# A change to a kernel

A Trainium2 kernel in Tile. Each change is traced through the code before it is run; then its result is given, and at the end why.

## The inputs

From the reference program:

~~~python
D_MODEL = 1024
BATCH = 1
SEQ = 1024
DEPTH = 1
DEC_BATCH = 8
DEC_SEQ = 1
PAST_LEN = 8192
PAGE_SIZE = 128
EXPAND = 2
D_INNER = EXPAND * D_MODEL
HEAD_DIM = 64
N_HEADS = D_INNER // HEAD_DIM
N_GROUPS = 8
HEADS_PER_GROUP = N_HEADS // N_GROUPS
D_STATE = 128
CONV_WIDTH = 4
CONV_DIM = D_INNER + 2 * N_GROUPS * D_STATE
CHUNK = 128
POOL_DIM = D_MODEL
POOL_WINDOWS = (2, 4, 8, 16)
N_POOL_GROUPS = len(POOL_WINDOWS)
POOL_GROUP_DIM = POOL_DIM // N_POOL_GROUPS
POOL_BUF = max(POOL_WINDOWS) - 1
D_FF = -(-8 * D_MODEL // (3 * 256)) * 256
IN_WIDTHS = (D_INNER, CONV_DIM, N_HEADS, POOL_DIM, D_MODEL, D_MODEL)
IN_DIM = sum(IN_WIDTHS)
EPS = 1e-6
kernel_name = 'hybrid_ssd_pool_gated_decoder_step'
_drawn_inputs = setup_inputs
def setup_inputs(seed: int = 0) -> dict:
    key = jax.random.key(seed)
    ks = jax.random.split(key, 24)
    f32 = jnp.float32
    nrm = lambda k, s, sc: jax.random.normal(k, s, f32) * sc
    gain = lambda k, n: 1.0 + nrm(k, (DEPTH, n), 0.05)
    dt0 = jnp.exp(jax.random.uniform(ks[10], (DEPTH, N_HEADS), f32, np.log(1e-3), np.log(1e-1)))
    return {
        'x_prompt': nrm(ks[0], (BATCH, SEQ, D_MODEL), 1.0),
        'x_sample': nrm(ks[1], (DEC_BATCH, DEC_SEQ, D_MODEL), 1.0),
        'state_conv': nrm(ks[2], (DEPTH, DEC_BATCH, CONV_WIDTH - 1, CONV_DIM), 1.0),
        'state_ssm': nrm(ks[3], (DEPTH, DEC_BATCH, N_HEADS, HEAD_DIM, D_STATE), 0.1),
        'state_pool': nrm(ks[4], (DEPTH, DEC_BATCH, POOL_BUF, POOL_DIM), 1.0),
        'norm_mix_pre': gain(ks[5], D_MODEL),
        'norm_mix_post': gain(ks[6], D_MODEL),
        'norm_ffn_pre': gain(ks[7], D_MODEL),
        'norm_ffn_post': gain(ks[8], D_MODEL),
        'w_in': nrm(ks[9], (DEPTH, D_MODEL, IN_DIM), D_MODEL ** -0.5),
        'conv_w': nrm(ks[11], (DEPTH, CONV_WIDTH, CONV_DIM), CONV_WIDTH ** -0.5),
        'conv_b': nrm(ks[12], (DEPTH, CONV_DIM), 0.01),
        'dt_bias': dt0 + jnp.log(-jnp.expm1(-dt0)),
        'a_log': jnp.log(jax.random.uniform(ks[13], (DEPTH, N_HEADS), f32, 1.0, 16.0)),
        'd_skip': 1.0 + nrm(ks[14], (DEPTH, N_HEADS), 0.1),
        'ssm_norm': gain(ks[15], D_INNER),
        'w_pool_group': nrm(ks[16], (DEPTH, N_POOL_GROUPS, POOL_GROUP_DIM, POOL_GROUP_DIM), POOL_GROUP_DIM ** -0.5),
        'pool_scale': 1.0 + nrm(ks[17], (DEPTH, POOL_DIM), 0.1),
        'w_branch_a': nrm(ks[18], (DEPTH, D_INNER, D_MODEL), D_INNER ** -0.5),
        'w_branch_b': nrm(ks[19], (DEPTH, POOL_DIM, D_MODEL), POOL_DIM ** -0.5),
        'w_out': nrm(ks[20], (DEPTH, D_MODEL, D_MODEL), D_MODEL ** -0.5),
        'w_ffn_in': nrm(ks[21], (DEPTH, D_MODEL, 2 * D_FF), D_MODEL ** -0.5),
        'w_ffn_out': nrm(ks[22], (DEPTH, D_FF, D_MODEL), D_FF ** -0.5),
    }
def setup_inputs(seed=0):
    import zlib
    import numpy as np
    out = dict(_drawn_inputs(seed))
    spreads = {}
    factors = {'conv_b': 3.791}
    for name, (base, spread) in spreads.items():
        noise = np.random.default_rng([zlib.crc32(name.encode()), seed]).standard_normal(out[name].shape)
        drawn = base * np.exp(spread * noise) if base else spread * noise
        out[name] = __import__('jax').numpy.asarray(drawn.astype(out[name].dtype))
    for name, factor in factors.items():
        out[name] = (out[name] * factor).astype(out[name].dtype)
    return out
~~~

## The kernel

This version passes the check below. Parts that the changes do not touch are left out, as marked.

~~~python
from contextlib import ExitStack
import concourse.bass as bass
import concourse.tile as tile
from concourse import mybir
from concourse.masks import make_identity
from concourse._compat import with_exitstack
F32 = mybir.dt.float32
F32R = mybir.dt.float32r
AF = mybir.ActivationFunctionType
ALU = mybir.AluOpType
AX = mybir.AxisListType
PSUM = bass.MemoryType.PSUM
DRAM = bass.MemoryType.DRAM
P = 128
SEQ = 1024
NS = 8
T = SEQ + NS
W = T // 3
KT = 8
TH = [slice(i * W, (i + 1) * W) for i in range(3)]
G = 8
# ... lines 22 to 24 left out
UW = 1060
CW = 1056
# ... lines 27 to 30 left out
LTH = (slice(0, 384), slice(384, 768), slice(768, T))
LTOK = (0, 128, 136)
NR = 36
WOUT = [(tuple(range(8)), (4, 5, 6, 7)), ((7, 6, 5, 4, 0, 1, 2, 3), ())]
Q = T // 4
QS = [slice(i * Q, (i + 1) * Q) for i in range(4)]
TOKQ = (0, 128, 130)
FILL = 4
UNITS = [u for i in range(FILL, NFF) for u in [(i, (0, 1))] + [(i - FILL, (1,))] * (i < 2 * FILL)]
PRODS = (("pj", "B11"), ("Sy", "B21"), ("pj", "T2"), ("T", "T1"), ("Sy", "B22"), ("pj", "T3"), ("pj", "T4"))
AHEAD = 4
PN0 = (1, 2, 3, 4, 5, 6, 8, 8, 10, 11, 11, 11)
PN1 = (0, 1, 4, 6, 6, 8, 9, 11, 13, 14)
XE = ((0, 0, 1, 1, 0, 0, 1, 1), (0, 0, 1, 1, 1, 0, 1, 1))
XA = ((1, 1, 1, 1), (0, 1, 1, 1))
FFE = (0, 0, 0, 0, 0, 0, 0, 0)
WSQ = (0, 1, 0, 0)
MIDS = (4, 6, 7)
# ... lines 49 to 59 stand in the diff
PP_GSSM, PP_PSC, PP_CB, PP_CW, PP_D = 32, 48, 56, 88, 216
NPP = 232
WZ, WX, WB, WC, WU, WGA, WGB = 0, 16, 32, 40, 48, 56, 64
def schedule(main, side, at, extra=(), run=None):
    for n, _ in enumerate(main):
        for i, m in enumerate(extra):
            if m == n:
                run(i)
        for _ in range(at.count(n)):
            next(side, None)
    for _ in side:
        pass
def interleave(main, side, steps):
    for _ in main:
        for _ in range(steps if side is not None else 0):
            if next(side, StopIteration) is StopIteration:
                side = None
                break
    if side is not None:
# ... lines 79 to 85 stand in the diff
    sync, act, dve, pool, pe = nc.sync, nc.scalar, nc.vector, nc.gpsimd, nc.tensor
    const = ctx.enter_context(tc.tile_pool(name="const", bufs=1))
    rp = ctx.enter_context(tc.tile_pool(name="rp", bufs=NR))
    wp = ctx.enter_context(tc.tile_pool(name="wp", bufs=2))
    dram = ctx.enter_context(tc.tile_pool(name="scr", bufs=1, space=DRAM))
    ps_ctx = ExitStack()
    ps = [ps_ctx.enter_context(tc.tile_pool(name="ps", bufs=2, space=PSUM))]
    xp_ctx = ExitStack()
    xp = xp_ctx.enter_context(tc.tile_pool(name="xp", bufs=4))
    def row(n=T, dt=F32, name="row"):
        return rp.tile([P, n], dt, name=name, tag="R")
    def bank(tag):
        return ps[0].tile([P, 512], F32, name=tag, tag=tag, bufs={"pj": 4, "T": 2, "S": 1, "y": 1}[tag])
    def dbank():
        return ps[0].tile([P, 1024], F32, name="dj", tag="dj", bufs=3)
# ... lines 101 to 107 stand in the diff
        for blk in range(4):
            want(("in", WU + blk), wi[WU + blk], eng=pool if blk == 1 else dve)
        want(("pool", 0), wpool[0], 512)
        for n, name in enumerate(PAIRS):
            for i in range(2):
# ... lines 113 to 129 stand in the diff
                    want(("wo", i, ob), wo[ob], eng=pool if i else dve, rows_=ob in kept)
        for j in range(FILL):
            for i in range(2):
                want(("ff", j, i), wfi[j, i], eng=dve if FFE[2 * j + i] else pool)
        for j, _ in UNITS:
            for i in range(2):
                want(("fr", j, i), wfi[j, i], raw="big" if i else "wr")
        for s in range(len(SLICES)):
            for i in range(2 if s == 0 else 4):
                want(("fo", s, i), wff[i] if s == 0 else wfo[s - 1, i], rows_=s == len(SLICES) - 1)
    stage = {"raw": [], "split": {}, "nd": 0, "ns": 0, "nu": 0}
    def w_dma():
        i = stage["nd"]
        if i < len(plan):
            _, src, n, _, _, kind = plan[i]
            if kind == "big":
                raw = big(n, "wu")
            elif kind == "xp":
                raw = xp.tile([P, T], F32, name="wu", tag="x")[:, :n]
            else:
                raw = wp.tile([P, n], F32, name="wr", tag="wr", bufs=2)
            sync.dma_start(out=raw, in_=src)
            stage["raw"].append(raw)
            stage["nd"] += 1
    def w_split():
        i = stage["ns"]
        if i < len(plan) and plan[i][5] is None:
            _, _, n, eng, rows_, _ = plan[i]
            raw = stage["raw"].pop(0)
            if rows_:
                wh, wl = row(n, F32R, "wh"), row(n, F32R, "wl")
            else:
                wh = wp.tile([P, n], F32R, name="wh", tag="wh", bufs=2)
                wl = wp.tile([P, n], F32R, name="wl", tag="wl", bufs=2)
# ... lines 164 to 168 left out
    def load_w(*key):
        i = stage["nu"]
        assert plan[i][0] == key, (plan[i][0], key)
        if stage["ns"] <= i:
            w_split()
        stage["nu"] += 1
        w_split()
        return stage["split"].pop(i)
# ... lines 177 to 216 left out
    def pcol(base, i):
        return ppt[:, base + i:base + i + 1]
    def mm3(out, wh, wl, xh, xl, start, stop):
        pe.matmul(out, wh, xh, start=start, stop=False)
        pe.matmul(out, wh, xl, start=False, stop=False)
        return pe.matmul(out, wl, xh, start=False, stop=stop)
    def sum_cols(bk, src, toks=TOK, c0=0):
        for i, off in enumerate(toks):
            pe.matmul(bk[:, c0 + i:c0 + i + 1], src[:, off:off + P], ones[:, 0:1], start=True, stop=True)
    def rstd_diag(bk, scale, epst, n=3):
# ... lines 227 to 242 left out
    def rstd_spread(dgs, toks=TOK, fence=None):
        ob = bank("T")
        for i, off in enumerate(toks):
            lo = toks[1] + P - off if i == 2 else 0
# ... lines 247 to 252 left out
    xh = [None] * KT
    xl = [None] * KT
# ... lines 255 to 268 left out
    def in_scale(th, rB):
        los = []
        sl = TH[th]
        for k in range(KT):
# ... lines 273 to 278 left out
            hi = act.copy(out=xh[k][:, sl], in_=x_rows[k][:, sl])
            lo = dve.tensor_tensor(out=xl[k][:, sl], in0=x_rows[k][:, sl], in1=xh[k][:, sl], op=ALU.subtract)
# ... lines 281 to 284 left out
    def in_units(wts, th, mids=()):
        pts = [bank("pj")[:, :W] for _ in wts]
        for k in range(KT):
            bs = slice(k * P, (k + 1) * P)
# ... lines 289 to 294 left out
    def in_unit(wt, th):
        return in_units([wt], th)[0]
    def load_in(blk):
        return load_w("in", blk)
    s_yb = dram.tile([KT, P, T], F32, name="s_yb")
# ... lines 300 to 302 left out
    def pool_proj(gi, first=False):
        us = [row(UW, name="U") for _ in range(2)]
        for U in us:
# ... lines 306 to 310 left out
        def evac(kb, th, pt):
            act.copy(out=us[kb][:, 16 + th * W:16 + (th + 1) * W], in_=pt)
        if first:
# ... lines 314 to 318 left out
            hi = in_scale(0, rB)
            with tc.issue_after(hi):
                ws.append(load_in(WU + 2 * gi + 1))
            for th in range(3):
# ... lines 323 to 325 left out
                pts = in_units(ws, th, {} if th == 2 else {MIDS[0]: lambda: dg.extend(in_rstd(nxt[th])),
# ... lines 327 to 336 left out
    def pool_group(gi, us):
        w = 2 << gi
        ds = []
        for kb in range(2):
            blk = 2 * gi + kb
            U = us[kb]
# ... lines 343 to 352 left out
            while st < w:
                lo = 16 - (w - 2 * st)
# ... lines 355 to 380 left out
    def pool_mix(gi, dh, dl, wts=None):
        wh, wl = wts or load_w("pool", gi)
        for ob in range(2):
            blk = 2 * gi + ob
            yb = row(name="yb")
            for th in range(3):
                pt = dbank() if gi else bank("pj")
                for k in range(2):
                    bs = slice(k * 256 + ob * P, k * 256 + ob * P + P)
# ... lines 390 to 409 left out
        pt = bank(("y", "S", "y")[th])
# ... lines 411 to 415 left out
        return act.copy(out=d4[:, TH[th]], in_=pt[:, :W]).ins
    def dt_phase(cp):
        pd = bank("T")
        for c in range(9):
            cs = slice(c * P, (c + 1) * P) if c < 8 else slice(T - P, T)
            pe.matmul(pd[:, c * 32:(c + 1) * 32], d4[:, cs], id4, start=True, stop=True)
        x3 = row(288, name="dx")
# ... lines 423 to 447 left out
    def dt_phase2(an):
# ... lines 449 to 451 left out
        b1 = bank("T")
        pe.matmul(b1[:, 0:256], tri, dta[:, 0:256], start=True, stop=True)
        pe.matmul(b1[:, 256:512], stri, dta[:, 0:256], start=True, stop=True)
        b2 = bank("T")
        pe.matmul(b2[:, 0:256], ones, dta[:, 0:256], start=True, stop=True)
        acf = acT.rearrange("p c h -> p (c h)")
        act.copy(out=acf, in_=b1[:, 0:256])
# ... lines 459 to 462 left out
        b3 = bank("T")
        pe.transpose(b3[:, 0:P], acf[:, 0:P], ident)
        pe.transpose(b3[:, P:2 * P], acf[:, P:2 * P], ident)
        ar = row(256, name="ar")
        dve.tensor_copy(out=ar, in_=b3[:, 0:256])
        sync.dma_start(out=s_ac.rearrange("(a c) h i -> (c h) a i", a=2), in_=ar.rearrange("p (a i) -> p a i", a=2))
        ea = row(256, name="ea")
        act.activation(out=ea, in_=b3[:, 0:256], func=AF.Exp)
# ... lines 471 to 477 left out
        b4 = bank("T")
        for q_ in range(2):
            for r2 in range(2):
                i = q_ * 2 + r2
                pe.transpose(b4[:16, i * P:(i + 1) * P], dsc[:, q_, r2, :], ident)
        dr = row(32, name="dr")
        drv = dr[:16].rearrange("p (i b) -> p i b", i=4)
        dve.tensor_copy(out=drv, in_=b4[:16].rearrange("p (i t) -> p i t", i=4)[:, :, P - NS:])
        sync.dma_start(out=s_dt.rearrange("q r (h b) -> h (q r) b", b=NS), in_=drv)
# ... lines 487 to 493 stand in the diff
    def t_sums():
        for k in range(4):
            eng = pool if k % 2 else dve
            a, b, c, d = (x_rows[i][:, sl] for i in (k, 4 + k) for sl in (lo_, hi_))
            eng.tensor_tensor(out=d, in0=d, in1=b, op=ALU.subtract)
            eng.tensor_tensor(out=b, in0=b, in1=a, op=ALU.subtract)
            eng.tensor_tensor(out=a, in0=a, in1=d, op=ALU.add)
            eng.tensor_tensor(out=c, in0=c, in1=a, op=ALU.subtract)
    def t_split():
        for k in range(4):
            if k % 2 == 0:
                t2.append((row(dt=F32R, name="t2h"), row(dt=F32R, name="t2l")))
            h, l = (r_[:, k % 2 * H:k % 2 * H + H] for r_ in t2[k // 2])
            act.copy(out=h, in_=x_rows[k][:, lo_])
            dve.tensor_tensor(out=l, in0=x_rows[k][:, lo_], in1=h, op=ALU.subtract)
        for k in range(4):
            h, l = row(dt=F32R, name="t43h"), row(dt=F32R, name="t43l")
            act.copy(out=h, in_=x_rows[4 + k])
            dve.tensor_tensor(out=l, in0=x_rows[4 + k], in1=h, op=ALU.subtract)
# ... lines 513 to 529 stand in the diff
        if name in ("T3", "T4"):
            return tuple(r_[:, hi_ if name == "T3" else lo_] for r_ in t43[k])
# ... lines 532 to 537 stand in the diff
    ring1 = []
    raw1 = {}
    def prep1(i):
        name, pi = items1[i]
        a_, b_ = slice(0, 512), slice(512, 1024)
        if name == "m":
            raw1["m"] = (load_raw("pr", "m", pi),) * 3
        elif pi == 0:
            g_, u_ = load_raw("pr", name, 0), load_raw("pr", name, 1)
            s_ = xp.tile([P, T], F32, name="ws", tag="x")
            raw1[name] = (g_, u_, s_)
            pool.tensor_tensor(out=s_[:, a_], in0=u_[:, a_], in1=u_[:, b_], op=ALU.add)
            pool.tensor_tensor(out=s_[:, b_], in0=s_[:, a_], in1=g_[:, a_], op=ALU.subtract)
        g_, u_, s_ = raw1[name]
        s_ = s_[:, :1024] if name != "m" else s_
        if name == "m":
            del raw1[name]
        elif pi == 1:
            pool.tensor_tensor(out=u_[:, a_], in0=g_[:, a_], in1=u_[:, a_], op=ALU.subtract)
        elif pi == 2:
            pool.tensor_tensor(out=s_[:, b_], in0=g_[:, b_], in1=s_[:, b_], op=ALU.subtract)
        elif pi == 6:
            del raw1[name]
        src = g_[:, a_] if name == "m" else (g_, s_, g_, u_, s_, u_, s_)[pi][:, (a_, b_, b_, a_, a_, b_, b_)[pi]]
        n_ = ("wh", "wl")[i % 2]
        w = wp.tile([P, 1024], F32R, name=n_, tag=n_, bufs=2)
        act.copy(out=w[:, a_], in_=src)
        dve.tensor_tensor(out=w[:, b_], in0=src, in1=w[:, a_], op=ALU.subtract)
        ring1.append(w)
# ... lines 567 to 573 stand in the diff
                pool.memset(r_[:, 0:o], 0.0)
        else:
            o = 0
            rs = [row(name="Z" if name[0] == "z" else "gt") for _ in range(2)]
        return rs, [r_[:, o + t * H:o + t * H + H] for r_ in rs for t in range(2)]
    pair = {}
    items1 = []
    for n, name in enumerate(PAIRS):
        items1 += [(name, pi) for pi in range(7)]
        if n in MIXES:
            items1.append(("m", MIXES[n]))
    def product1(i):
        name, pi = items1[i]
        if name == "m":
            w = ring1.pop(0)
            gi, hl = pend.pop(0)
# ... lines 590 to 592 left out
        if pi == 0:
            pair["rows"], pair["q"] = pair_rows(name)
        q11, q12, q21, q22 = (two_(q_) for q_ in pair["q"])
        w = ring1.pop(0)
        if pi in (0, 1, 3, 4):
            pair[pi] = dbank()
        pt = pair[{2: 0, 5: 3, 6: 4}.get(pi, pi)]
        first = pi in (0, 1, 3, 4)
        for b_ in range(2):
            cs = slice(b_ * Q, b_ * Q + Q)
            o = pt[:, b_ * 512:b_ * 512 + Q]
            for k in range(4):
                h, l = operand1(PROD1[pi], k)
                wh_, wl_ = w[:, k * P:(k + 1) * P], w[:, 512 + k * P:512 + (k + 1) * P]
                pe.matmul(o, wh_, h[:, cs], start=first and k == 0, stop=False, skip_group_check=True)
                pe.matmul(o, wh_, l[:, cs], start=False, stop=False, skip_group_check=True)
                pe.matmul(o, wl_, h[:, cs], start=False, stop=k == 3, skip_group_check=True)
        v = pt.rearrange("p (b c) -> p b c", b=2)[:, :, :Q]
        if pi == 0:
            act.copy(out=q22, in_=v)
        elif pi == 1:
            dve.tensor_tensor(out=q12, in0=q22, in1=v, op=ALU.add)
        elif pi == 2:
            act.copy(out=q11, in_=v)
        elif pi == 3:
            dve.tensor_tensor(out=q22, in0=q12, in1=v, op=ALU.add)
        elif pi == 4:
            dve.tensor_tensor(out=q22, in0=q22, in1=v, op=ALU.add)
        elif pi == 5:
            dve.tensor_tensor(out=q21, in0=q12, in1=v, op=ALU.add)
        else:
            dve.tensor_tensor(out=q12, in0=q12, in1=v, op=ALU.add)
    def conv(U, S, cb):
        def tap(k):
            i = 32 + cb * 4 + k
            return hcw[:, i:i + 1]
# ... lines 629 to 635 stand in the diff
    def finish_pair(name, rs):
        kind = name.rstrip("0123456789")
# ... lines 638 to 648 stand in the diff
                pool.tensor_copy(out=spots(U)[:, :, 0:3], in_=pv_[:, j])
                pool.tensor_copy(out=spots(U)[:, :, 3], in_=nw[:, j])
# ... lines 651 to 664 stand in the diff
        else:
            for j in (1, 0):
                act.activation(out=rs[j], in_=rs[j], func=AF.Tanh, scale=0.5)
                sync.dma_start(out=(s_ga if kind == "ga" else s_gb)[2 * n + j], in_=rs[j])
                yield
    dt_setup()
    us = pool_proj(0, True)
    cp = dt_mm(2)
    t_sums()
    t_split()
    us1 = pool_proj(1)
    t1_split()
    pool_mix(0, *pool_split(pool_group(0, us)))
    an = dt_phase(cp)
    ps_ctx.close()
    ps_ctx = ExitStack()
    ps[0] = ps_ctx.enter_context(tc.tile_pool(name="ps1", bufs=2, space=PSUM))
    x_rows.clear()
# ... lines 683 to 710 stand in the diff
    rBs = ssacc
    srd = [None]
    def ssm_rms(th, step):
        if step == 0:
            bk = bank("T")
            sum_cols(bk, ssacc[:, TH[th]])
            srd[0] = rstd_diag(bk, 1.0 / 2048, eps4)
# ... lines 718 to 779 stand in the diff
        return S[:, SOFF:SOFF + 32].rearrange("p (b k) -> p b k", k=4)[:, :, 0]
    def ssd(g):
        d = grp[g]
        SB, SC, SX = d["B"], d["C"], (d["x0"], d["x1"])
        tb = bank("T")
        bcs = sp.tile([P, 2, NS], F32, name="bcs", tag="bcs", bufs=1)
        for i, S in enumerate((SB, SC)):
            pool.tensor_copy(out=bcs[:, i], in_=samples(S))
        pe.transpose(tb[:16, 0:P], bcs.rearrange("p a b -> p (a b)"), ident)
        bcr = sp.tile([16, P], F32, name="bcr", tag="bcr", bufs=1)
        act.copy(out=bcr, in_=tb[:16, 0:P])
        sync.dma_start(out=s_bc[g].rearrange("a (b n) -> (a b) n", n=P), in_=bcr)
        Y = [row(name="Y") for _ in range(2)]
        hs = slice(4 * g, 4 * g + 4)
# ... lines 794 to 796 left out
        def stage1(c):
            cs = slice(c * P, (c + 1) * P)
            tb = bank("T")
            pe.transpose(tb[:, 0:P], SB[:, cs], ident)
            pe.transpose(tb[:, P:2 * P], SX[0][:, cs], ident)
# ... lines 802 to 827 left out
        def stage2(c, BT, xdt, wx, eA, E):
# ... lines 829 to 852 left out
            if c % 2 == 1:
                for a in range(2):
# ... lines 855 to 857 left out
                    c2 = 1 if c == 1 else 0
# ... lines 859 to 861 left out
        bc = []
        dst = {}
        def v3(t):
            return t.rearrange("p (b n) -> p b n", n=P)
        def decode(a, step):
            hp = 2 * g + a
            if step == 0:
# ... lines 869 to 875 left out
                dve.tensor_tensor(out=dx, in0=samples(SX[a]), in1=dts[:, 0, hp * 8:hp * 8 + 8], op=ALU.mult)
                tmp = row(1024, name="tmp") if a == 0 else bc[0]
                pool.tensor_tensor(out=v3(tmp), in0=v3(bc[0]), in1=b4x(dx, P), op=ALU.mult)
                dve.tensor_tensor(out=v3(st), in0=v3(st), in1=b4x(dts[:, 1, hp * 8:hp * 8 + 8], P), op=ALU.mult)
                dst[a] = (st, tmp)
            elif step == 1:
                st, tmp = dst[a]
                dve.tensor_tensor(out=st, in0=st, in1=tmp, op=ALU.add)
                sync.dma_start(out=o_ssms[hp], in_=v3(st))
                pool.tensor_tensor(out=tmp, in0=st, in1=bc[1], op=ALU.mult)
            else:
                st, tmp = dst.pop(a)
                ys = sp.tile([P, NS], F32, name="ys", tag="ys", bufs=1)
                dve.reduce_sum(out=ys, in_=v3(tmp), axis=AX.X)
                dve.scalar_tensor_tensor(out=Y[a][:, SEQ:T], in0=samples(SX[a]), scalar=pcol(PP_D, hp), in1=ys,
                                         op0=ALU.mult, op1=ALU.add)
        st1 = {}
        for u in range(2 * NCH + 2):
            if u % 2 == 0 and u < 2 * NCH:
                st1[u // 2] = stage1(u // 2)
            if u >= 3 and u % 2 == 1:
                c = (u - 3) // 2
# ... lines 898 to 904 stand in the diff
            if u < 2 * NCH + 1:
                yield
        sync.dma_start(out=o_ssmp[g], in_=hst[0].rearrange("p r q -> p (r q)"))
        for a in range(2):
            blk = 2 * g + a
            dve.tensor_tensor(out=Y[a], in0=Y[a], in1=d[f"z{a}"], op=ALU.mult)
            sync.dma_start(out=s_y[blk], in_=Y[a])
            if blk == 0:
                act.activation(out=ssacc, in_=Y[a], func=AF.Square)
            else:
                q = row(name="q")
                act.activation(out=q, in_=Y[a], func=AF.Square)
# ... lines 917 to 1012 stand in the diff
    xr = {}
    keep = {}
    H2 = 2 * Q
    def chunk(c):
        return slice(c * H2, (c + 1) * H2)
    def load_xr(c):
        xr[c] = []
        for i in range(4):
            r_ = row(name="xr")
            sync.dma_start(out=r_.rearrange("p (o t) -> p o t", o=2), in_=xT[:, 2 * i:2 * i + 2, chunk(c)])
            xr[c].append(r_)
    def sq_add(src, sl, first, eng=pool):
        if first:
            act.activation(out=sacc[:, sl], in_=src, func=AF.Square)
        else:
            q = big(sl.stop - sl.start, "sq")
            act.activation(out=q, in_=src, func=AF.Square)
            eng.tensor_tensor(out=sacc[:, sl], in0=sacc[:, sl], in1=q, op=ALU.add)
    def sum_diag(c):
        bk = bank("T")
        for p in range(2):
            sum_cols(bk, sacc[:, QS[2 * c + p]], TOKQ, 3 * p)
# ... lines 1035 to 1037 left out
    def wout_pass(c):
        order, kept = WOUT[c]
        for i, ob in enumerate(order):
            wh, wl = keep.pop(ob) if ob in keep else load_w("wo", c, ob)
# ... lines 1042 to 1045 left out
            dst = mo[c][ob // 2][:, ob % 2 * H2:ob % 2 * H2 + H2]
            for p in range(2):
                pt = bank("pj")[:, :Q]
                for k in range(KT):
                    bs = slice(k * P, (k + 1) * P)
# ... lines 1051 to 1055 left out
    B = [{}, {}]
# ... lines 1057 to 1059 left out
        elif name in ("B22", "B21"):
# ... lines 1061 to 1064 left out
    def pair(name):
        return row(dt=F32R, name=name + "h"), row(dt=F32R, name=name + "l")
    def post_norm(c):
# ... lines 1068 to 1070 left out
        for i in range(4):
            r_ = mo[c][i]
# ... lines 1073 to 1087 left out
        B[c].update(B11=pair("b11"), B2=[pair("b2") for _ in range(2)], T=[pair("bt") for _ in range(4)])
# ... lines 1089 to 1094 left out
        def split(h, l, src, eng=dve):
            act.copy(out=h, in_=src)
            eng.tensor_tensor(out=l, in0=src, in1=h, op=ALU.subtract)
# ... lines 1098 to 1131 left out
    def fill_units():
        for j in range(FILL):
            wgt = [load_w("ff", j, i) for i in range(2)]
            wk = row(name="wk")
            pts = []
            for i, (wh, wl) in enumerate(wgt):
                for p in range(2):
                    pt = bank("pj")[:, :Q]
                    for k in range(KT):
                        bs = slice(k * P, (k + 1) * P)
# ... lines 1142 to 1152 left out
    def prep(u, pi):
# ... lines 1154 to 1156 left out
        g_, u_, s_ = sums[u]
        lo_, hi_ = slice(0, 512), slice(512, 1024)
        if pi == 0:
            src = g_[:, lo_]
        elif pi == 1:
            src = g_[:, hi_]
        elif pi == 2:
            dve.tensor_tensor(out=s_[:, lo_], in0=u_[:, lo_], in1=u_[:, hi_], op=ALU.add)
            src = s_[:, hi_]
            dve.tensor_tensor(out=src, in0=s_[:, lo_], in1=g_[:, lo_], op=ALU.subtract)
        elif pi == 3:
            src = s_[:, lo_]
        elif pi == 4:
            src = s_[:, hi_]
            dve.tensor_tensor(out=src, in0=g_[:, hi_], in1=src, op=ALU.subtract)
        elif pi == 5:
            src = s_[:, lo_]
            dve.tensor_tensor(out=src, in0=g_[:, lo_], in1=u_[:, lo_], op=ALU.subtract)
        else:
            src = u_[:, hi_]
# ... lines 1177 to 1180 left out
        else:
            n_ = ("wh", "wl")[t]
            w = wp.tile([P, 1024], F32R, name=n_, tag=n_, bufs=2)
        act.copy(out=w[:, lo_], in_=src)
# ... lines 1185 to 1188 left out
    def product(i):
        u, pi = slots[i]
        j, cs = UNITS[u]
# ... lines 1192 to 1230 left out
        act.copy(out=h, in_=raw)
# ... lines 1232 to 1234 left out
    def ffn_out(s, ths=TH, last=False):
# ... lines 1236 to 1239 left out
        for wi_ in range(1024 // cw):
# ... lines 1241 to 1243 left out
            wh, wl = w_
            for o2 in range(cw // P):
# ... lines 1246 to 1250 left out
                for sl in ths:
                    n = sl.stop - sl.start
                    pt = bank("pj")[:, :n]
                    for k in range(nk):
                        bs = slice(k * cw + o2 * P, k * cw + o2 * P + P)
# ... lines 1256 to 1268 left out
    def finish(sl, toks):
        hr = []
        n = sl.stop - sl.start
        for i in range(0, KT, 2):
            r_ = row(2 * n, name="hr").rearrange("p (o t) -> p o t", o=2)
# ... lines 1274 to 1281 left out
        for ob in range(KT):
# ... lines 1283 to 1305 left out
        for _ in ffn_out(s):
# ... lines 1307 to 1310 left out
    side = None
    for sl, toks in zip(LTH, ((0, 128, 256), (0, 128, 256), LTOK)):
        interleave(ffn_out(s, (sl,), True), side, 1)
        side = finish(sl, toks)
    for _ in side:
        pass
_OUTS = {
    "yT": (P, KT, T), "o_conv": (G, P, 4, 27), "o_ssmp": (G, P, 256), "o_ssms": (16, P, NS, P),
    "o_poolp": (P, KT, 15), "o_pools": (P, KT, NS, 15),
}
def layout(inputs):
    import numpy as np
    a = {k: np.asarray(v) for k, v in inputs.items()}
    c = np.ascontiguousarray
    o = {}
    x = np.concatenate([a["x_prompt"][0], a["x_sample"][:, 0]], 0)
    o["xT"] = c(x.T.reshape(KT, P, T).transpose(1, 0, 2))
    def blocks(w, n):
        k = w.shape[0] // P
        return c(w.reshape(k, P, w.shape[1] // n, n).transpose(2, 1, 0, 3))
    w_in = a["w_in"][0]
    main = np.concatenate([w_in[:, :6144], w_in[:, 6176:]], 1)
# ... lines 1333 to 1340 stand in the diff
    wd = a["w_ffn_out"][0]
    o["wff"] = blocks(wd[:256], 512)
    o["wfo"] = np.stack([blocks(w, 256) for w in wd[256:].reshape(5, 512, 1024)])
    def cols(v):
        return v.reshape(-1, P).T
    cw = a["conv_w"][0].reshape(4, 32, P).transpose(2, 1, 0).reshape(P, 128)
    dk = np.repeat(a["d_skip"][0].reshape(16, 2).T, 64, axis=0)
    o["pp"] = c(np.concatenate([cols(a["norm_mix_pre"][0]), cols(a["norm_mix_post"][0]),
                                cols(a["norm_ffn_pre"][0]), cols(a["norm_ffn_post"][0]),
                                cols(a["ssm_norm"][0]), cols(a["pool_scale"][0]), cols(a["conv_b"][0]),
                                cw, dk], 1))
    o["rows"] = np.concatenate([a["dt_bias"][0], a["a_log"][0]])
    sc = a["state_conv"][0].reshape(24, 32, P).transpose(1, 2, 0)
    order = [[16 + g, 24 + g, 2 * g, 2 * g + 1] for g in range(G)]
    o["prevc"] = c(sc[np.array(order)].transpose(0, 2, 1, 3).reshape(G, P, 4, NS, 3))
    o["prevp"] = c(a["state_pool"][0].reshape(NS, 15, KT, P).transpose(3, 2, 0, 1))
    o["sssm"] = c(a["state_ssm"][0].reshape(NS, 16, P, P).transpose(1, 2, 0, 3))
    return o
def unlayout(r):
    import numpy as np
    c = np.ascontiguousarray
    y = r["yT"].transpose(2, 1, 0).reshape(T, 1024)
    oc = r["o_conv"].transpose(3, 0, 2, 1)
    conv = np.concatenate([oc[:, :, 2:4].reshape(27, 2048), oc[:, :, 0].reshape(27, 1024),
# ... lines 1365 to 1369 left out
    return tuple(c(v) for v in (y[None, :SEQ], y[SEQ:, None], conv[None, None, :3],
                                ssmp, poolp, conv[3:].reshape(1, NS, 3, 4096), ssms, pools))
# ... lines 1372 to 1383 left out
~~~

## The check

Each version is built for the chip and then run in the instruction-level simulator with its race detector on. The run must end, and the outputs must be finite and agree with the reference within bounds. A version can fail by a data race, a semaphore race, a deadlock, NaN or inf, wrong values, a read of memory that it has not written, or a refusal by the build. The simulator fills memory that was never written with NaN and refuses most reads of bytes that still belong to an earlier tile. Tile gives a tile its slot at its first write; tiles of one tag take their slots in the order in which the code first writes them, while other ready work may be reordered; a deadlock over slots is found when the kernel is built.

## Change 1, to the kernel above

~~~diff
--- before.py
+++ after.py
@@ -49,11 +49,8 @@
 PREP = (13, 13, 13)
 TPOOL = (((0,), ()), ((), (0, 1)))
 H = T // 2
-ZS = (0, 1, 2, 3, 4, 5, 6, 7)
-GREG = 2
-PAIRS = ("ga0 u2 x0 z0 ga1 u3 x1 z1 ga2 x2 z2 ga3 x3 z3 gb0 x4 z4 gb1 x5 z5 gb2 x6 z6 x7 z7").split()
-PAIRS = [p for p in PAIRS if p[0] != "z" or int(p[1:]) in ZS]
-MIXES = {0: 1, 4: 2, 8: 3}
+PAIRS = ("ga0 u2 z0 u3 ga1 x0 z1 x1 b0 z2 c0 ga2 x2 z3 x3 z4 b1 c1 ga3 x4 z5 x5 gb0 b2 z6 c2 gb1 x6 x7 z7 b3 gb2 c3 gb3").split()
+MIXES = {0: 1, 2: 2, 5: 3}
 RING = 3
 PROD1 = ("B11", "T2", "B21", "T3", "T1", "T4", "B22")
 PP_G1, PP_GPOST, PP_GFFN, PP_GFPOST = 0, 8, 16, 24
@@ -79,7 +76,7 @@
         for _ in side:
             pass
 @with_exitstack
-def layer_kernel(ctx: ExitStack, tc: tile.TileContext, xT, wi, wdt, wpool, wba, wbb, wo, wfi,
+def layer_kernel(ctx: ExitStack, tc: tile.TileContext, xT, wi, wdt, wpool, wbr, wo, wfi,
                  wff, wfo, pp, rows, prevc, prevp, sssm,
                  yT, o_conv, o_ssmp, o_ssms, o_poolp, o_pools):
     nc = tc.nc
@@ -101,7 +98,7 @@
     plan = []
     def pair_base(name):
         kind = name.rstrip("0123456789")
-        return {"ga": WGA, "gb": WGB, "u": WU, "x": WX, "z": WZ}[kind] + 2 * int(name[len(kind):])
+        return {"ga": WGA, "gb": WGB, "u": WU, "x": WX, "z": WZ, "b": WB, "c": WC}[kind] + 2 * int(name[len(kind):])
     def want(key, src, n=1024, eng=dve, rows_=False, raw=None):
         plan.append((key, src if len(src.shape) == 2 else src.rearrange("p k c -> p (k c)"), n, eng, rows_, raw))
     def plan_weights():
@@ -113,17 +110,9 @@
                 want(("pr", name, i), wi[pair_base(name) + i], raw="xp" if i else "wr")
             if n in MIXES:
                 want(("pr", "m", MIXES[n]), wpool[MIXES[n]], 512, raw="wr")
-        for g in range(G):
-            for blk in (WB + g, WC + g):
-                want(("in", blk), wi[blk])
-            if g not in ZS:
-                for i in range(2):
-                    want(("in", WZ + 2 * g + i), wi[WZ + 2 * g + i])
-        for ob in range(KT - GREG, KT):
-            want(("in", WGB + ob), wi[WGB + ob])
-        for qi in range(6):
-            for obp in range(4):
-                want(("br", qi, obp), wba[qi, obp] if qi < 4 else wbb[qi - 4, obp], eng=pool if qi == 0 else dve)
+        for s in range(3):
+            for ob in range(KT):
+                want(("br", s, ob), wbr[s, ob], eng=dve if s == 2 else pool)
         for i, (order, kept) in enumerate(WOUT):
             for ob in order:
                 if i == 0 or ob not in WOUT[0][1]:
@@ -487,7 +476,6 @@
         for r2 in range(2):
             sync.dma_start(out=dts[r2 * 64:(r2 + 1) * 64],
                            in_=s_dt[:, r2, :].unsqueeze(0).broadcast_to([64, 2, P]))
-    s_b12 = dram.tile([2, 4, P, H], F32, name="s_b12")
     lo_, hi_ = slice(0, H), slice(H, T)
     t2 = []
     t43 = []
@@ -513,17 +501,8 @@
             t43.append((h, l))
     def t1_split():
         for k in range(4):
-            for i, r_ in enumerate((xh[k], xl[k])):
-                sync.dma_start(out=s_b12[i, k], in_=r_[:, hi_].bitcast(F32))
-        for k in range(4):
             act.copy(out=xh[k][:, hi_], in_=x_rows[k][:, hi_])
             dve.tensor_tensor(out=xl[k][:, hi_], in0=x_rows[k][:, hi_], in1=xh[k][:, hi_], op=ALU.subtract)
-    def restore():
-        for k in range(4):
-            for i, r_ in enumerate((xh[k], xl[k])):
-                sync.dma_start(out=r_[:, hi_].bitcast(F32), in_=s_b12[i, k])
-        t2.clear()
-        t43.clear()
     def operand1(name, k):
         if name == "T2":
             return tuple(r_[:, k % 2 * H:k % 2 * H + H] for r_ in t2[k // 2])
@@ -532,6 +511,8 @@
         i = k if name in ("B11", "T1") else 4 + k
         return tuple(r_[:, hi_ if name in ("T1", "B22") else lo_] for r_ in (xh[i], xl[i]))
     s_x = dram.tile([16, P, CW], F32, name="s_x")
+    s_b = dram.tile([G, P, CW], F32, name="s_b")
+    s_c = dram.tile([G, P, CW], F32, name="s_c")
     s_z = dram.tile([16, P, T], F32, name="s_z")
     s_ga = dram.tile([KT, P, T], F32, name="s_ga")
     s_gb = dram.tile([KT, P, T], F32, name="s_gb")
@@ -567,7 +548,7 @@
     def two_(ap):
         return ap.rearrange("p (b c) -> p b c", b=2)
     def pair_rows(name):
-        if name[0] in "ux":
+        if name[0] in "uxbc":
             o = 16 if name[0] == "u" else 3
             rs = [row(UW, name="U") for _ in range(2)]
             for r_ in rs:
@@ -629,7 +610,10 @@
         act.activation(out=S[:, :CW], in_=U[:, 0:CW], func=AF.Identity, scale=tap(0), bias=hcw[:, cb:cb + 1])
         for k in range(1, 4):
             dve.scalar_tensor_tensor(out=S[:, :CW], in0=U[:, k:k + CW], scalar=tap(k), in1=S[:, :CW], op0=ALU.mult, op1=ALU.add)
+            if k < 3:
+                yield
         act.activation(out=U[:, 0:CW], in_=S[:, :CW], func=AF.Tanh)
+        yield
         dve.scalar_tensor_tensor(out=S[:, :CW], in0=U[:, 0:CW], scalar=1.0, in1=S[:, :CW], op0=ALU.add, op1=ALU.mult)
     def spots(U):
         return U[:, SOFF:SOFF + 32].rearrange("p (b k) -> p b k", k=4)
@@ -638,11 +622,19 @@
         n = int(name[len(kind):])
         if kind == "u":
             pend.append((n, pool_split(pool_group(n, rs))))
-        elif kind == "x":
+        elif kind in "xbc":
+            if kind == "x":
+                src = [(n, 2), (n, 3)]
+                cbs, dst = (2 * n, 2 * n + 1), s_x
+            else:
+                src = [(2 * n, "bc".index(kind)), (2 * n + 1, "bc".index(kind))]
+                cbs = tuple((16 if kind == "b" else 24) + 2 * n + j for j in range(2))
+                dst = s_b if kind == "b" else s_c
             pv_ = const.tile([P, 2, NS, 3], F32, name="pvx", tag="pvx", bufs=1)
-            sync.dma_start(out=pv_, in_=prevc[n][:, 2:4])
             cs_ = const.tile([P, 2, 27], F32, name="csx", tag="csx", bufs=1)
             nw = const.tile([P, 2, NS], F32, name="nwx", tag="nwx", bufs=1)
+            for j in range(2):
+                sync.dma_start(out=pv_[:, j], in_=prevc[src[j][0]][:, src[j][1]])
             for j in (1, 0):
                 U = rs[j]
                 pool.tensor_copy(out=nw[:, j], in_=U[:, 3 + SEQ:3 + T])
@@ -651,14 +643,18 @@
                 pool.tensor_copy(out=cs_[:, j].rearrange("p (b k) -> p b k", k=3),
                                  in_=U[:, SEQ - 1:SEQ + 35].rearrange("p (b k) -> p b k", k=4)[:, :, 1:4])
                 S = row(UW, name="S")
-                conv(U, S, 2 * n + j)
-                sync.dma_start(out=s_x[2 * n + j], in_=S[:, :CW])
-                yield
-            sync.dma_start(out=o_conv[n][:, 2:4], in_=cs_)
+                yield from conv(U, S, cbs[j])
+                sync.dma_start(out=dst[2 * n + j], in_=S[:, :CW])
+                if j:
+                    yield
+            for j in range(2):
+                sync.dma_start(out=o_conv[src[j][0]][:, src[j][1]], in_=cs_[:, j])
+            yield
         elif kind == "z":
             for j in (1, 0):
                 t = row(name="tz")
                 act.activation(out=t, in_=rs[j], func=AF.Tanh, scale=0.5)
+                yield
                 dve.scalar_tensor_tensor(out=rs[j], in0=t, scalar=1.0, in1=rs[j], op0=ALU.add, op1=ALU.mult)
                 sync.dma_start(out=s_z[2 * n + j], in_=rs[j])
                 yield
@@ -683,28 +679,63 @@
     pend = [(1, pool_split(pool_group(1, us1)))]
     for i in range(RING):
         prep1(i)
-    tail = iter(())
+    tails = []
+    def step_tail():
+        while tails and next(tails[0], StopIteration) is StopIteration:
+            tails.pop(0)
+    s_y = dram.tile([16, P, T], F32, name="s_y")
+    s_bc = dram.tile([G, 2, NS * P], F32, name="s_bc")
+    SRC = ([s_yb[k] for k in range(8)], [s_y[k] for k in range(8)], [s_y[8 + k] for k in range(8)])
+    ops = [[None] * 8 for _ in range(3)]
+    raws = {}
+    def fetch(s, k):
+        raws[s, k] = row(name="qr")
+        sync.dma_start(out=raws[s, k], in_=SRC[s][k])
+    def split_op(s, k):
+        r_ = raws.pop((s, k))
+        h = row(dt=F32R, name="qh")
+        l = row(dt=F32R, name="ql")
+        if s == 0:
+            act.copy(out=h, in_=r_)
+            dve.tensor_tensor(out=l, in0=r_, in1=h, op=ALU.subtract)
+        else:
+            gain = pcol(PP_GSSM, 8 * s - 8 + k)
+            act.activation(out=h, in_=r_, func=AF.Copy, scale=gain)
+            dve.scalar_tensor_tensor(out=l, in0=r_, scalar=gain, in1=h, op0=ALU.mult, op1=ALU.subtract)
+        ops[s][k] = (h, l)
     for i, (name, pi) in enumerate(items1):
         if i + RING < len(items1):
             prep1(i + RING)
         product1(i)
-        next(tail, None)
+        step_tail()
+        if i == len(items1) - 6:
+            t2.clear()
+            fetch(0, 0)
+            split_op(0, 0)
+            fetch(0, 1)
+        elif i == len(items1) - 3:
+            xh[:4], xl[:4] = [None] * 4, [None] * 4
+            for k in range(1, 4):
+                split_op(0, k)
+                fetch(0, k + 1)
+        elif i == len(items1) - 2:
+            t43.clear()
+            for k in range(4, 7):
+                split_op(0, k)
+                fetch(0, k + 1)
         if name != "m" and pi == 6:
-            for _ in tail:
-                pass
-            tail = finish_pair(name, pair["rows"])
+            tails.append(finish_pair(name, pair["rows"]))
             if name == PAIRS[1]:
                 dt_phase2(an)
-    for _ in tail:
-        pass
+    while tails:
+        step_tail()
     pair.clear()
     xp_ctx.close()
     ps_ctx.close()
     ps_ctx = ctx.enter_context(ExitStack())
     ps[0] = ps_ctx.enter_context(tc.tile_pool(name="ps2", bufs=2, space=PSUM))
-    restore()
-    s_y = dram.tile([16, P, T], F32, name="s_y")
-    s_bc = dram.tile([G, 2, NS * P], F32, name="s_bc")
+    xh[:], xl[:] = [None] * KT, [None] * KT
+    split_op(0, 7)
     ssd_ctx = ExitStack()
     sp = ssd_ctx.enter_context(tc.tile_pool(name="sp", bufs=2))
     ssacc = const.tile([P, T], F32, name="ssacc")
@@ -718,62 +749,10 @@
         else:
             act.copy(out=ssacc[:, TH[th]], in_=rstd_spread(srd[0]))
     grp = [dict() for _ in range(G)]
-    def conv_proj(g):
-        d = grp[g]
-        pvc = sp.tile([P, 2, NS, 3], F32, name="pvc", tag="pvc", bufs=1)
-        sync.dma_start(out=pvc, in_=prevc[g][:, 0:2])
-        cs = sp.tile([P, 2, 27], F32, name="cs", tag="cs", bufs=1)
-        for j, (key, blk, cb) in enumerate((("B", WB + g, 16 + g), ("C", WC + g, 24 + g))):
-            wt = load_in(blk)
-            U = row(UW, name="U")
-            pool.memset(U[:, 0:3], 0.0)
-            us = spots(U)
-            pool.tensor_copy(out=us[:, :, 0:3], in_=pvc[:, j])
-            for th in range(3):
-                pt = in_unit(wt, th)
-                if th < 2:
-                    act.copy(out=U[:, 3 + th * W:3 + (th + 1) * W], in_=pt)
-                else:
-                    act.copy(out=U[:, 3 + 2 * W:3 + SEQ], in_=pt[:, :W - NS])
-                    act.copy(out=us[:, :, 3], in_=pt[:, W - NS:])
-                if th < 2:
-                    yield
-            pool.tensor_copy(out=cs[:, j].rearrange("p (b k) -> p b k", k=3),
-                             in_=U[:, SEQ - 1:SEQ + 35].rearrange("p (b k) -> p b k", k=4)[:, :, 1:4])
-            S = row(UW, name="S")
-            d[key] = S
-            conv(U, S, cb)
-            if j == 1:
-                sync.dma_start(out=o_conv[g][:, 0:2], in_=cs)
-                for i in range(2):
-                    d[f"x{i}"] = row(UW, name="SX")
-                    sync.dma_start(out=d[f"x{i}"][:, :CW], in_=s_x[2 * g + i])
-            yield
-    def z_proj(g):
-        d = grp[g]
-        for j in range(2):
-            wt = load_in(WZ + 2 * g + j)
-            Z = row(name="Z")
-            d[f"z{j}"] = Z
-            for th in range(3):
-                pt = in_unit(wt, th)
-                act.activation(out=Z[:, TH[th]], in_=pt, func=AF.Tanh, scale=0.5)
-                dve.scalar_tensor_tensor(out=Z[:, TH[th]], in0=Z[:, TH[th]], scalar=1.0, in1=pt,
-                                         op0=ALU.add, op1=ALU.mult)
-                yield
-    def group_proj(g):
-        yield from conv_proj(g)
-        if g not in ZS:
-            yield from z_proj(g)
-    def gates():
-        for ob in range(KT - GREG, KT):
-            wt = load_in(WGB + ob)
-            gt = row(name="gt")
-            for th in range(3):
-                pt = in_unit(wt, th)
-                act.activation(out=gt[:, TH[th]], in_=pt, func=AF.Tanh, scale=0.5)
-                yield
-            sync.dma_start(out=s_gb[ob], in_=gt)
+    def load_group(g):
+        for key, src in (("B", s_b[g]), ("C", s_c[g]), ("x0", s_x[2 * g]), ("x1", s_x[2 * g + 1])):
+            grp[g][key] = row(UW, name="S" + key)
+            sync.dma_start(out=grp[g][key][:, :CW], in_=src)
     def b4x(ap, n):
         return ap.unsqueeze(2).broadcast_to([P, ap.shape[1], n])
     def samples(S):
@@ -898,7 +877,9 @@
                 stage2(c, *st1.pop(c))
             if u in (4, 6, 8, 10, 12, 14):
                 decode(int(u >= 10), (u - 4) // 2 % 3)
-            if u == 15 and g in ZS:
+            if u == 14 and g + 1 < G:
+                load_group(g + 1)
+            if u == 15:
                 for a in range(2):
                     d[f"z{a}"] = row(name="Z")
                     sync.dma_start(out=d[f"z{a}"], in_=s_z[2 * g + a])
@@ -917,96 +898,95 @@
                 pool.tensor_tensor(out=ssacc, in0=ssacc, in1=q, op=ALU.add)
         d.clear()
         yield
-    quarters = [("a", q) for q in range(4)] + [("b", q) for q in range(2)]
-    qraw = {}
-    def load_quarter(i):
-        kind, q = quarters[i]
-        src = s_y if kind == "a" else s_yb
-        qraw[i] = []
-        for j in range(4):
-            r_ = row(name="qr")
-            sync.dma_start(out=r_, in_=src[4 * q + j])
-            qraw[i].append(r_)
-        nxt_q[0] = ([], [])
-    def split_quarter(i, j):
-        kind, q = quarters[i]
-        r_ = qraw[i][j]
-        h = row(dt=F32R, name="qh")
-        l = row(dt=F32R, name="ql")
-        if kind == "b":
-            act.copy(out=h, in_=r_)
-            dve.tensor_tensor(out=l, in0=r_, in1=h, op=ALU.subtract)
-        else:
-            gain = pcol(PP_GSSM, 4 * q + j)
-            act.activation(out=h, in_=r_, func=AF.Copy, scale=gain)
-            dve.scalar_tensor_tensor(out=l, in0=r_, scalar=gain, in1=h, op0=ALU.mult, op1=ALU.subtract)
-        nxt_q[0][0].append(h)
-        nxt_q[0][1].append(l)
-        if j == 3:
-            del qraw[i]
-    nxt_q = [None]
-    for _ in group_proj(0):
-        pass
-    for g in range(1, G):
-        interleave(group_proj(g), ssd(g - 1), 3 if g - 1 in ZS else 2)
-    interleave(gates(), ssd(G - 1), 3)
-    load_quarter(0)
-    for j in range(4):
-        split_quarter(0, j)
-    ssd_ctx.close()
-    lp = ctx.enter_context(tc.tile_pool(name="lp", bufs=4))
+    lp = []
     def big(n=T, name="big", dt=F32):
-        return lp.tile([P, n], dt, name=name, tag="big")
-    m = [None] * KT
+        return lp[0].tile([P, n], dt, name=name, tag="big")
     mh = [None] * 8
     ml = [None] * 8
+    s_ma = dram.tile([KT, P, T], F32, name="s_ma")
+    s_mb = dram.tile([KT, P, T], F32, name="s_mb")
     def part(rows_, name, q4, k):
         i = q4 * 2 + k // 4
         if rows_[i] is None:
             rows_[i] = row(dt=F32R, name=name)
         return rows_[i][:, k % 4 * Q:k % 4 * Q + Q]
-    for qi, (kind, q) in enumerate(quarters):
-        qh, ql = nxt_q[0]
-        for obp in range(4):
-            wh, wl = load_w("br", qi, obp)
-            if obp == 0 and qi + 1 < len(quarters):
-                load_quarter(qi + 1)
-            for o2 in range(2):
-                ob = 2 * obp + o2
-                if 3 <= ob <= 6 and qi + 1 < len(quarters):
-                    split_quarter(qi + 1, ob - 3)
-                if qi == 0:
-                    m[ob] = row(name="m")
-                if qi == 1 and 1 <= ob <= 6:
-                    ssm_rms((ob - 1) // 2, (ob - 1) % 2)
-                for pi, sl in enumerate(TH if qi < 5 else QS):
-                    n = sl.stop - sl.start
-                    if qi >= 3:
-                        gt = big(n, "gl")
-                        sync.dma_start(out=gt, in_=(s_ga if kind == "a" else s_gb)[ob][:, sl])
-                    pt = bank("pj")[:, :n]
-                    for k in range(4):
-                        bs = slice(k * 256 + o2 * P, k * 256 + o2 * P + P)
-                        mm3(pt, wh[:, bs], wl[:, bs], qh[k][:, sl], ql[k][:, sl], k == 0, k == 3)
-                    if qi == 0:
-                        act.copy(out=m[ob][:, sl], in_=pt)
-                    elif kind == "a":
-                        dve.tensor_tensor(out=m[ob][:, sl], in0=m[ob][:, sl], in1=pt, op=ALU.add)
-                        if q == 3:
-                            dve.scalar_tensor_tensor(out=gt, in0=gt, scalar=1.0, in1=rBs[:, sl],
-                                                     op0=ALU.add, op1=ALU.mult)
-                            dve.tensor_tensor(out=m[ob][:, sl], in0=m[ob][:, sl], in1=gt, op=ALU.mult)
-                    else:
-                        dve.scalar_tensor_tensor(out=gt, in0=gt, scalar=1.0, in1=pt,
-                                                 op0=ALU.add, op1=ALU.mult)
-                        dve.tensor_tensor(out=m[ob][:, sl], in0=m[ob][:, sl], in1=gt, op=ALU.add)
-                        if q == 1:
-                            hi, lo = part(mh, "mh", pi, ob), part(ml, "ml", pi, ob)
-                            act.activation(out=hi, in_=m[ob][:, sl], func=AF.Copy, scale=0.5)
-                            dve.scalar_tensor_tensor(out=lo, in0=m[ob][:, sl], scalar=0.5,
-                                                     in1=hi, op0=ALU.mult, op1=ALU.subtract)
-        del qh, ql
-    del m
+    def branch(s):
+        for ob in range(KT):
+            wh, wl = load_w("br", s, ob)
+            if s == 2:
+                gt, ma, mb = (big(name=n_) for n_ in ("gl", "ma", "mb"))
+                for r_, d_ in ((gt, s_ga), (ma, s_ma), (mb, s_mb)):
+                    sync.dma_start(out=r_, in_=d_[ob])
+                sls = QS
+            else:
+                gt = row(name="gl")
+                if s == 0:
+                    sync.dma_start(out=gt, in_=s_gb[ob])
+                sls = TH
+            pts = [None] * len(sls)
+            if s == 2 and ob == 0:
+                for th in range(3):
+                    ssm_rms(th, 0)
+                    ssm_rms(th, 1)
+            def mms(i, k):
+                sl = sls[i]
+                if k == 0:
+                    pts[i] = bank("pj")[:, :sl.stop - sl.start]
+                bs = slice(k * P, (k + 1) * P)
+                h, l = ops[s][k]
+                mm3(pts[i], wh[:, bs], wl[:, bs], h[:, sl], l[:, sl], k == 0, k == 7)
+            def evac(i):
+                sl, pt = sls[i], pts[i]
+                g_ = gt[:, sl]
+                if s == 0:
+                    dve.scalar_tensor_tensor(out=g_, in0=g_, scalar=1.0, in1=pt, op0=ALU.add, op1=ALU.mult)
+                elif s == 1:
+                    act.copy(out=g_, in_=pt)
+                else:
+                    m_ = ma[:, sl]
+                    dve.tensor_tensor(out=m_, in0=m_, in1=pt, op=ALU.add)
+                    dve.scalar_tensor_tensor(out=g_, in0=g_, scalar=1.0, in1=rBs[:, sl], op0=ALU.add, op1=ALU.mult)
+                    dve.tensor_tensor(out=m_, in0=m_, in1=g_, op=ALU.mult)
+                    pool.tensor_tensor(out=m_, in0=m_, in1=mb[:, sl], op=ALU.add)
+                    hi, lo = part(mh, "mh", i, ob), part(ml, "ml", i, ob)
+                    act.activation(out=hi, in_=m_, func=AF.Copy, scale=0.5)
+                    dve.scalar_tensor_tensor(out=lo, in0=m_, scalar=0.5, in1=hi, op0=ALU.mult, op1=ALU.subtract)
+            edge = ob == 0 or ob == KT - 1
+            if edge and s < 2 or ob == 0:
+                for k in range(8):
+                    for i in range(len(sls)):
+                        mms(i, k)
+                    if ob == KT - 1:
+                        ops[s][k] = None
+                        if k == 0:
+                            fetch(s + 1, 0)
+                        if k < 7:
+                            fetch(s + 1, k + 1)
+                        split_op(s + 1, k)
+                    if k in (2, 5):
+                        yield
+                for i in range(len(sls)):
+                    evac(i)
+                yield
+            else:
+                for i in range(len(sls)):
+                    for k in range(8):
+                        mms(i, k)
+                    evac(i)
+                    yield
+            if s < 2:
+                sync.dma_start(out=(s_mb, s_ma)[s][ob], in_=gt)
+    def chain(g0, g1):
+        for g in range(g0, g1):
+            yield from ssd(g)
+    load_group(0)
+    interleave(branch(0), chain(0, 4), 3)
+    interleave(branch(1), chain(4, 8), 3)
+    ssd_ctx.close()
+    lp.append(ctx.enter_context(tc.tile_pool(name="lp", bufs=4)))
+    for _ in branch(2):
+        pass
+    ops.clear()
     s_h = dram.tile([KT, P, T], F32, name="s_h")
     sacc = ssacc
     mo = [[None] * 4, [None] * 4]
@@ -1333,8 +1313,8 @@
     o["wi"] = blocks(main, P)
     o["wdt"] = blocks(w_in[:, 6144:6176], 32)[0]
     o["wpool"] = c(a["w_pool_group"][0].reshape(4, 2, P, 256).transpose(0, 2, 1, 3))
-    o["wba"] = np.stack([blocks(w, 256) for w in a["w_branch_a"][0].reshape(4, 512, 1024)])
-    o["wbb"] = np.stack([blocks(w, 256) for w in a["w_branch_b"][0].reshape(2, 512, 1024)])
+    wa = a["w_branch_a"][0]
+    o["wbr"] = np.stack([blocks(w, P) for w in (a["w_branch_b"][0], wa[:1024], wa[1024:])])
     o["wo"] = blocks(a["w_out"][0], P)
     wf = a["w_ffn_in"][0]
     o["wfi"] = np.stack([blocks(wf[:, :NFF * P], P), blocks(wf[:, NFF * P:], P)], 1)
~~~

### Trace

1. The hunks in order.
- Constants: `ZS` and `GREG` go. `PAIRS` has 34 names, now with `b0..b3` and `c0..c3`, and `MIXES` is {0:1, 2:2, 5:3}.
- Signature: `wba`, `wbb` become `wbr`.
- `pair_base` gains `WB`, `WC`. The plan gets 3 x 8 keys `("br", s, ob)`, and the `"in"` keys for B, C, z and gb go.
- `s_b12`, `restore` and the saves in `t1_split` go. DRAM tiles `s_b`, `s_c` appear.
- `pair_rows` takes "b" and "c". `conv` becomes a generator.
- `finish_pair` handles x, b, c through tags `pvx`, `csx`, `nwx`.
- The pair loop gets a queue `tails`, and `fetch`/`split_op` on tag "R".
- `conv_proj`, `z_proj`, `gates` go; `load_group` reads `s_b`, `s_c`, `s_x`.
- The `u == 14` and `u == 15` lines of `ssd` load the next group and z.
- The quarters become `branch(s)`, interleaved with `chain`; DRAM `s_ma`, `s_mb` appear.
- `layout` builds `wbr`.

2. Do the plan and the items agree? Both walk `PAIRS` with `MIXES` inserted after positions 0, 2 and 5. `wbr` stacks w_branch_b, then w_branch_a rows 0..1023, then the rest. `SRC` gives s_yb, s_y[0..7], s_y[8..15], and the gain index `8 * s - 8 + k` gives 0..15. They match.

3. Is `pend` filled before each mix? Mix 1 finds the entry made before the loop. u2 is position 1. The tail of ga0 needs three calls, done well before u2 ends. The tail of u2 runs at product 0 of z0, so mix 2 after z0 has its entry. u3 at position 3 runs during ga1, before mix 3 after x0. Each mix has its entry.

4. Does `conv` still run for x, b, c? It is called only through `yield from`, and the removed block held the only other call. For b, `cbs` is 16 + 2n + j with prevc slot 0; for c it is 24 + 2n + j with slot 1. These agree with `order` in `layout`. Every o_conv slot 0..3 of every group is written.

5. Do the tails pile up rows? An x tail has 3 + 1 yields for j = 1 and 3 + 1 for j = 0, so 8; a pair gives 7 steps. For `x6 x7 z7`: at product 0 of z7 the live rows are 2 of z7, 2 of x7, and 2 plus one S of x6, so 7. xh, xl, t2 and t43 hold 16 + 4 + 8 = 28, and 28 + 7 = 35 against NR = 36. At product 0 of b3: 2 + 2 + 3 again. At product 0 of c3: c3 2, gb2 2, b3 3. It fits, on the printed allocations.

6. Are operands dropped before their last use? The last pair gb3 has `PROD1` at len-7..len-1. len-6 is T2, the last reader of `t2`. len-3 is T1, the last reader of xh[0..3], since B11 came earlier. len-2 is T4, the last reader of `t43`. B21 and B22 use xh[4..7], dropped after the loop. The drops are in order, and each frees more rows than the splits then take.

7. Are the DRAM reads of `load_group` behind their writes? All pair tails are drained by `while tails: step_tail()` before `load_group(0)`, and `s_x`, `s_b`, `s_c`, `s_z`, `s_ga`, `s_gb` are written there. `[:, :CW]` is both written and read. It closes.

8. Are `s_y` reads in `fetch` behind the writes? The yields must be counted. `ssd` runs `for u in range(2 * NCH + 2)`. With SEQ = 1024 in chunks of 128, NCH is 8 (its definition is left out, but 256 columns of 32 heads in `dt_phase2` also give 8), so u runs 0..17. `if u < 2 * NCH + 1: yield` gives 17 yields. After the loop come `sync.dma_start(out=s_y[blk], in_=Y[a])` for both a, then `d.clear()` and one more yield. So each `ssd` takes 18 calls, and its two s_y writes are traced in its 18th. In `chain(0, 4)`: s_y[0], s_y[1] at call 18, s_y[2], s_y[3] at 36, s_y[4], s_y[5] at 54, s_y[6], s_y[7] at 72.

9. Next, `branch(0)`. ob = 0 takes the edge path: yields at k = 2, k = 5 and after the evacuations, so 3. ob = 1..6 yield once per slice of `TH`, 3 each, 18. Before ob = 7 there are 21 yields. `interleave(..., 3)` makes 3 calls of the side after each, so 63 calls: groups 0..2 are complete and ssd(3) has had 9.

10. In ob = 7, `edge and s < 2` holds. At k = 0: `fetch(1, 0)` and `fetch(1, 1)`; k = 1: `fetch(1, 2)`; k = 2: `fetch(1, 3)`, then yield 22, 66 calls. At k = 3: `fetch(1, 4)`; k = 4: `fetch(1, 5)`; both were written at call 54. At k = 5: `fetch(1, 6)`, before yield 23, while 66 calls have been made. s_y[6] is written at call 72.

11. Does anything defer that read? `fetch` does `sync.dma_start(out=raws[s, k], in_=SRC[s][k])` at once, and `SRC[1][6]` is `s_y[6]`. Dependencies follow the traced order, so the read has no earlier write of that slice to wait for; the later write of ssd(3) is placed after the read. `s_y` is one DRAM tile partly written by groups 0..2, but slice 6 has no writer under any name before this read. `fetch(1, 7)` at k = 6 comes after yield 23, 69 calls, and s_y[7] is also unwritten. The remaining 3 calls to 72 come only after the last yield of ob = 7.

12. The second pass repeats it: `chain(4, 8)` with `branch(1)` reads s_y[14] at 66 calls and s_y[15] at 69, written at 72. Other places: the row count during `branch` is less than certain because lines of `ssd` are left out, and `ssm_rms` at s = 2 comes after all groups have added to `ssacc`.

13. Forecast: the reads of s_y[6] and s_y[7] come first in traced order and on every schedule, as no edge makes them wait for ssd(3). The DMA loads bytes that nothing has written, NaN in the simulator, into `qr` and then into the split. A read of never-written memory is the expected first failure; a NaN report would be its second form.

Verdict before the run: it reads memory that it has not written, or goes out of bounds (chance of passing: 6 in 100).

### Result

The version produced NaN or inf.

~~~text
NonfiniteError: s_y_1017 has 132096 nan elements, 100%
~~~

## Trying a fix

Steps 8 to 11 found it, and step 12 the repeat at s_y[14] and s_y[15]: the message's 132096 elements are one 128 x 1032 slice of `s_y`, wholly NaN. The repair must finish all 72 `ssd` calls before `ob` = 7 in both passes.

~~~diff
--- before.py
+++ after.py
@@ -981,6 +981,6 @@
             yield from ssd(g)
     load_group(0)
-    interleave(branch(0), chain(0, 4), 3)
-    interleave(branch(1), chain(4, 8), 3)
+    interleave(branch(0), chain(0, 4), 4)
+    interleave(branch(1), chain(4, 8), 4)
     ssd_ctx.close()
     lp.append(ctx.enter_context(tc.tile_pool(name="lp", bufs=4)))
~~~

At 4 calls per yield, call 72 falls at yield 18, before the 21 yields that precede `ob` = 7, so every `s_y` write is traced before its `fetch`. The split in `ob` = 7 then overlaps only the 4 rows that `load_group` has loaded ahead, so tag "R" should be less pressed than before. A second fault may hide in `branch(2)` or later, behind this early stop; the printed formulas there agree, so a pass is likely. Chance of passing: 82 in 100.

The patched version passed the check.

The run bears out the cause, but not for each pass by itself; the patched version was not run on a chip. The patch cures the fault. In traced order the `ssd` work ends at yield 18, so the last 6 yields of `branch(0)` and of `branch(1)` have none beside them. Neither line was tested alone. "must finish all 72 `ssd` calls before `ob` = 7" is too strict: at a steady count per yield, call 72 by yield 22, before k = 5 of that block, suffices. The 4 rows that `load_group` has loaded ahead are there only in the first pass: in `ssd(7)` the test `g + 1 < G` is false, and nothing is loaded ahead.

## Why change 1 failed

A read waits only for writes traced before it. Tile takes its dependencies from the order in which the code makes the accesses, and in interleaved generators that order is the count of calls made. Before the change, the printed loops ran `ssd(G - 1)` to its end before `load_quarter(0)` read `s_y`, so no count mattered. A chip would be harmed: by the code's order, the DMA would take stale DRAM bytes into the branch product.

The trace in hindsight. The forecast named the right reads, and steps 8 to 11 decided it. Step 13, and the verdict with it, misjudged the form of the report: "a NaN report would be its second form"; the run reported NaN at once. Step 8 inferred `NCH` because its definition is left out. Group 3 writes in call 8 * NCH + 8; the failure puts that after call 66, and the patched version's 88 calls by yield 22 put it no later, so the runs alone allow 8 to 10, and 1024 tokens in chunks of 128 give 8. Step 12 left the row count open because lines of `ssd` are left out; a deadlock over slots is found when the kernel is built, and both versions reached the run, so the rows fit. The second-pass fault of step 12 was not seen by itself, since the first run stopped at one slice and the patch raised the count in both passes.

To carry over. When a consumer generator is interleaved with the generator that writes what it reads, count the calls made before each read against the call that holds the write. Equal totals at the end (24 x 3 = 72 here) do not show that a read before the last yields comes after its write.
